# A change to a kernel

A Trainium2 kernel in Tile for eight cores. Each change is traced through the code before it is run; then its result is given, and at the end why.

## The inputs

From the reference program:

~~~python
D_MODEL = 1024
BATCH = 1
SEQ = 512
DEPTH = 1
PLE_DIM = 256
D_MIX = D_MODEL
CONV_CH = D_MIX // 2
CONV_GROUPS = 8
CONV_WIDTH = 31
ATTN_WIDTH = D_MIX - CONV_CH
HEAD_DIM = 64
N_HEADS = ATTN_WIDTH // HEAD_DIM
ROT_DIM = HEAD_DIM // 4
ROPE_THETA = 500000.0
MOBA_BLOCK = 256
MOBA_TOPK = 3
Q_CHUNK = 16
N_GROUPS = 4
EXPERTS_PER_GROUP = 8
N_EXPERTS = N_GROUPS * EXPERTS_PER_GROUP
TOPK_IN_GROUP = 2
D_EXPERT = D_MODEL // 4
IN_COLS = 2 * CONV_CH + 3 * ATTN_WIDTH
EPS = 1e-6
kernel_name = 'hymba_conformer_moba_hmoe_block'
_drawn_inputs = setup_float32
def setup_float32(seed: int = 0) -> dict:
    key = jax.random.key(0)
    ks = jax.random.split(key, 24)
    f32 = jnp.float32
    nrm = lambda k, shape, s: jax.random.normal(k, shape, f32) * s
    L = DEPTH
    return {
        'x': nrm(ks[0], (BATCH, SEQ, D_MODEL), 1.0),
        'p': nrm(ks[1], (DEPTH, BATCH, SEQ, PLE_DIM), 1.0),
        'g_mix': 1.0 + nrm(ks[2], (L, D_MODEL), 0.02),
        'w_in': nrm(ks[3], (L, D_MODEL, IN_COLS), D_MODEL ** -0.5),
        'w_dw': nrm(ks[4], (L, CONV_WIDTH, CONV_CH), CONV_WIDTH ** -0.5),
        'b_dw': nrm(ks[5], (L, CONV_CH), 0.02),
        'conv_ln_g': 1.0 + nrm(ks[6], (L, CONV_CH), 0.02),
        'conv_ln_b': nrm(ks[7], (L, CONV_CH), 0.02),
        'beta_conv': 1.0 + nrm(ks[8], (L, CONV_CH), 0.02),
        'beta_attn': 1.0 + nrm(ks[9], (L, ATTN_WIDTH), 0.02),
        'w_out': nrm(ks[10], (L, D_MIX, D_MODEL), D_MIX ** -0.5),
        'g_ffn': 1.0 + nrm(ks[11], (L, D_MODEL), 0.02),
        'w_group': nrm(ks[12], (L, D_MODEL, N_GROUPS), D_MODEL ** -0.5),
        'b_group': nrm(ks[13], (L, N_GROUPS), 0.01),
        'w_erouter': nrm(ks[14], (L, N_GROUPS, D_MODEL, EXPERTS_PER_GROUP), D_MODEL ** -0.5),
        'b_erouter': nrm(ks[15], (L, N_GROUPS, EXPERTS_PER_GROUP), 0.01),
        'w_gate': nrm(ks[16], (L, N_EXPERTS, D_MODEL, D_EXPERT), D_MODEL ** -0.5),
        'w_up': nrm(ks[17], (L, N_EXPERTS, D_MODEL, D_EXPERT), D_MODEL ** -0.5),
        'w_down': nrm(ks[18], (L, N_EXPERTS, D_EXPERT, D_MODEL), D_EXPERT ** -0.5),
        'g_ple': 1.0 + nrm(ks[19], (L, D_MODEL), 0.02),
        'w_ple_gate': nrm(ks[20], (L, D_MODEL, D_MODEL), D_MODEL ** -0.5),
        'b_ple_gate': nrm(ks[21], (L, D_MODEL), 0.02),
        'w_ple_proj': nrm(ks[22], (L, PLE_DIM, D_MODEL), PLE_DIM ** -0.5),
        'g_final': 1.0 + nrm(ks[23], (D_MODEL,), 0.02),
    }
def setup_float32(seed=0):
    import zlib
    import numpy as np
    out = dict(_drawn_inputs(seed))
    spreads = {}
    factors = {'conv_ln_g': 10.525,
     'conv_ln_b': 11.102,
     'beta_conv': 11.3,
     'beta_attn': 10.546,
     'b_group': 31.334,
     'b_erouter': 34.079,
     'g_ple': 64.0,
     'b_ple_gate': 64.0,
     'g_final': 8.495,
     'g_ffn': 4.983}
    for name, (base, spread) in spreads.items():
        noise = np.random.default_rng([zlib.crc32(name.encode()), seed]).standard_normal(out[name].shape)
        drawn = base * np.exp(spread * noise) if base else spread * noise
        out[name] = __import__('jax').numpy.asarray(drawn.astype(out[name].dtype))
    for name, factor in factors.items():
        out[name] = (out[name] * factor).astype(out[name].dtype)
    return out
def setup_inputs():
    return {k: jnp.asarray(v).astype(jnp.bfloat16) for k, v in setup_float32(0).items()}
~~~

## The kernel

This version passes the check below. Parts that the changes do not touch are left out, as marked.

~~~python
import numpy as np
import concourse.bass as bass
from concourse import mybir
F32 = mybir.dt.float32
BF = mybir.dt.bfloat16
H16 = mybir.dt.float16
ALU = mybir.AluOpType
AF = mybir.ActivationFunctionType
AX = mybir.AxisListType
PE_T, ACT_T, DVE_T = mybir.EngineType.PE, mybir.EngineType.Activation, mybir.EngineType.DVE
CORES = ("core_a", "core_b", "hbm")
def input_shard_spec():
    return {
        "p": (None, None, CORES, None),
        "w_dw": (None, None, CORES),
        "b_dw": (None, CORES),
    }
def _rope_tables():
    pos = np.arange(512, dtype=np.float32)
    inv = np.power(np.float32(500000.0), -np.arange(0, 16, 2, dtype=np.float32) / 16)
    ang = pos[:, None] * inv[None, :]
    c, s = np.cos(ang).T, np.sin(ang).T
    C = np.ones((80, 512), np.float32)
    S = np.zeros((80, 512), np.float32)
    for b in (0, 64):
        C[b:b + 8] = c
        C[b + 8:b + 16] = c
        S[b:b + 8] = -s
        S[b + 8:b + 16] = s
    C[0:64] *= 0.125
    S[0:64] *= 0.125
    return np.stack([C, S], 1).astype(np.float16)
def kernel(tc, ins, outs):
    nc = tc.nc
    from contextlib import ExitStack
    with ExitStack() as es:
        sb = es.enter_context(tc.sbuf_pool(name="sb", bufs=1))
        tm = es.enter_context(tc.sbuf_pool(name="tm", bufs=8))
        with tc.manual_schedule():
# ... lines 40 to 46 stand in the diff
        for n in [n for n in pools if n in ("bank", "dbl", "sgl")][::-1]:
            pools.pop(n).release()
        for n, b in bufs.items():
            pools[n] = tc.alloc_tile_pool(name=n, bufs=b, space=bass.MemoryType.PSUM, reuse_waits="tile")
    psum(bank=8)
    def T(shape, dt, name, **k):
        if name in TMP:
            return tm.tile(shape, dt, name=name, tag="t")
        if name in EARLY:
            if "ea" not in pools:
                pools["ea"] = tc.alloc_tile_pool(name="ea", bufs=1)
            return pools["ea"].tile(shape, dt, name=name, **k)
        if name in LATE:
            if "la" not in pools:
                pools["ea"].release()
                pools["la"] = tc.alloc_tile_pool(name="la", bufs=1, reuse_waits="tile")
            return pools["la"].tile(shape, dt, name=name, **k)
        return sb.tile(shape, dt, name=name, **k)
    def P(shape=(128, 512), dt=F32, name="bank"):
        pool = pools["bank"] if "bank" in pools else pools["sgl"]
        return pool.tile(list(shape), dt, name=name, tag="bank")
    def D():
        return pools["dbl"].tile([128, 4, 256], F32, name="dbl", tag="dbl")
    V, S, G, PE, SY = nc.vector, nc.scalar, nc.gpsimd, nc.tensor, nc.sync
    out = outs[0]
    yr = T([128, 4, 64], H16, "yr")
    ar = T([128, 4, 64], H16, "ar")
# ... lines 74 to 82 stand in the diff
def _main(tc, nc, ins, out, T, P, D, psum, V, S, G, PE, SY, cc, yr, ar, hr, ge, er, fr):
    sems = cc.sems
    x = ins["x"][0]
    xa = T([128, 4, 1024], BF, "xa")
    xv = x.rearrange("(t p) d -> p t d", p=128)
    for t in range(4):
        SY.dma_start(out=xa[:, t, :], in_=xv[:, t, :])
    prB = T([32, 64], BF, "prB")
    S.dma_start(out=prB[0:31, :], in_=ins["w_dw"][0])
    S.dma_start(out=prB[31:32, :], in_=ins["b_dw"][:, :])
    pcol = T([128, 5, 8], BF, "pcol")
    def pload(i, n, eng=SY):
        src = ins[n][0] if len(ins[n].shape) == 2 else ins[n][:]
        eng.dma_start(out=pcol[:, i, :], in_=src.rearrange("(p k) -> p k", k=8))
    pload(0, "g_mix", S)
    pid = nc.sync.partition_id()
    wi = T([128, 8, 5, 64], BF, "wi")
    wv = ins["w_in"][0].rearrange("(p k) (c n) -> p k c n", k=8, c=5)
    for c in (0, 1, 2, 3, 4):
        SY.dma_start(out=wi[:, :, c, :], in_=wv[:, :, c, bass.ds(pid * 64, 64)])
    tab = T([80, 2, 512], H16, "tab")
    SY.dma_start(out=tab[:], in_=nc.inline_tensor(_rope_tables(), "rope")[:, :, :])
    ccol = T([128, 4, 4], BF, "ccol")
    for i, n in enumerate(("conv_ln_g", "conv_ln_b", "beta_conv", "beta_attn")):
        SY.dma_start(out=ccol[:, i, :], in_=ins[n][0].rearrange("(p a) -> p a", a=4))
    xo = T([64, 1024], BF, "xo")
    SY.dma_start(out=xo[:], in_=x[bass.ds(pid * 64, 64), :])
    po = T([64, 256], BF, "po")
    SY.dma_start(out=po[:], in_=ins["p"][0, 0])
    wo = T([128, 8, 1024], BF, "wo")
    wov = ins["w_out"][0].rearrange("(h p a) d -> h p a d", h=2, a=4)
    SY.dma_start(out=wo[:, 0:4], in_=wov[0])
    wr = T([128, 4, 8, 8], BF, "wr")
    SY.dma_start(out=wr[:], in_=ins["w_erouter"][0].rearrange("g (p k) e -> p g k e", k=8))
    wrg = T([128, 8, 4], BF, "wrg")
    SY.dma_start(out=wrg[:], in_=ins["w_group"][0].rearrange("(p k) g -> p k g", k=8))
    for i, n in ((1, "g_ffn"), (2, "g_ple"), (3, "g_final"), (4, "b_ple_gate")):
        pload(i, n)
    brow = T([1, 36], BF, "brow")
    SY.dma_start(out=brow[:, 0:4], in_=ins["b_group"][:, :])
    SY.dma_start(out=brow[:, 4:36], in_=ins["b_erouter"][:, :, :].rearrange("o g e -> o (g e)"))
    wg = T([128, 4, 8, 256], BF, "wg")
    wu = T([128, 4, 8, 256], BF, "wu")
    wd = T([128, 4, 2, 1024], BF, "wd")
    wpg = T([128, 8, 1024], BF, "wpg")
    wpp = T([128, 2, 1024], BF, "wpp")
    def load_e(dst, n, es):
        k = dst.shape[2]
        for e in es:
            w = ins[n][0, bass.ds(pid + 8 * e, 1)]
            SY.dma_start(out=dst[:, e], in_=w.rearrange("o (p k) n -> p (o k) n" if k == 8 else "o (k p) n -> p (o k) n", k=k))
# ... lines 134 to 139 stand in the diff
                    pattern=[[-1, 128]], channel_multiplier=1)
    wz = T([128, 512], BF, "wz")
    V.memset(wz[:], 0.0)
    onesf = T([128, 128], F32, "onesf")
    V.memset(onesf[:], 1.0)
    onesb = T([128, 1], BF, "onesb")
    V.memset(onesb[:], 1.0)
    mhalf = T([128, 4], F32, "mhalf")
    V.memset(mhalf[:], -0.5)
    scr1 = T([128, 1], F32, "scr1")
    G.tensor_tensor(scr1[:], onesf[:, 0:1], mhalf[:, 0:1], op=ALU.pow)
    idb = T([128, 128], BF, "idb")
    V.tensor_copy(idb[:], ident[:])
    idh = T([128, 128], H16, "idh")
    V.tensor_copy(idh[:], ident[:])
    perm = T([128, 80], H16, "perm")
    V.memset(perm[:], 0.0)
    for b in (0, 64):
        V.tensor_copy(perm[:, b:b + 8], idh[:, b + 8:b + 16])
        V.tensor_copy(perm[:, b + 8:b + 16], idh[:, b:b + 8])
    cmask = T([128, 128], BF, "cmask")
    G.memset(cmask[:], 0.0)
    G.affine_select(out=cmask[:], in_=cmask[:], compare_op=ALU.is_ge, fill=-1e30, base=0,
                    pattern=[[-1, 128]], channel_multiplier=1)
    U2 = T([128, 286], H16, "U2")
    V.memset(U2[0:64, 0:30], 0.0)
    scr2 = T([128, 1], F32, "scr2")
    S.activation(scr2[:], mhalf[:, 0:1], AF.Exp)
    def warm(n, w=512):
        b = P()
        for _ in range(n):
            PE.matmul(b[:, 0:w], wz[:, 0:128], wz[:, 0:w], start=True, stop=True)
    warm(5)
    wdw = T([128, 32], F32, "wdw")
    pB_ps = P([64, 32], BF)
    PE.transpose(pB_ps[:], prB[:], idb[0:32, 0:32])
    V.tensor_copy(wdw[0:64], pB_ps[:])
    S.copy(wdw[64:128], pB_ps[:])
    warm(6)
    dg = T([128, 31, 128], H16, "dg")
    def diag(j, eng):
        eng.tensor_scalar(dg[:, j, :], (ident if eng is G else idh)[:], wdw[:, j:j + 1], 0.5, op0=ALU.mult, op1=ALU.mult)
    gmf = T([128, 8], F32, "gmf")
    V.tensor_copy(gmf[:], pcol[:, 0, :])
    for j in range(0, 4):
        diag(j, G)
# ... lines 186 to 193 left out
    def sq_act(t, c0, c1, col):
        S.activation(junk[0][:, c0:c1], xa[:, t, c0:c1], AF.Square, scale=1.0 / 32, accum_out=ssq[:, col:col + 1])
    def sq_dve(t, c0, c1, col):
        V.scalar_tensor_tensor(junk[1][:, c0:c1], xa[:, t, c0:c1], 1.0 / 1024, xa[:, t, c0:c1], op0=ALU.mult, op1=ALU.mult, accum_out=ssq[:, col:col + 1])
    def norm_pow(t):
        if t == 3:
            G.tensor_scalar(ssq[:, t:t + 1], ssq[:, t:t + 1], ssq[:, 4:5], 1e-6, op0=ALU.add, op1=ALU.add)
        else:
            G.tensor_scalar(ssq[:, t:t + 1], ssq[:, t:t + 1], 1e-6, None, op0=ALU.add)
        G.tensor_tensor(rstd[:, t:t + 1], ssq[:, t:t + 1], mhalf[:, 0:1], op=ALU.pow)
    def norm_d(t):
        drs[t] = T([128, 128], H16, f"dr{t}")
        V.tensor_scalar(drs[t][:], idh[:], rstd[:, t:t + 1], None, op0=ALU.mult)
    tps = {}
    def norm_tr(t):
        xk = xa[:, t, :].rearrange("p (m k) -> p k m", k=8)
        for h in range(2):
            tp = P([128, 4, 128])
            for k in range(4):
                PE.matmul(tp[:, k, :], xk[:, h * 4 + k, :], drs[t][:], start=True, stop=True)
            tps[t, h] = tp
    def norm_e(t, h, eng):
        cs = slice(t * 128, (t + 1) * 128)
        tp = tps[t, h]
        if eng is V:
            V.tensor_tensor(hT[:, 4 * h:4 * h + 4, cs], tp[:], pcol[:, 0, 4 * h:4 * h + 4].unsqueeze(2).to_broadcast([128, 4, 128]), op=ALU.mult)
        else:
            for k in range(4):
                S.activation(hT[:, 4 * h + k, cs], tp[:, k, :], AF.Copy, scale=gmf[:, 4 * h + k:4 * h + k + 1])
# ... lines 223 to 249 left out
    for j in range(4, 16):
        diag(j, G)
# ... lines 252 to 256 left out
    p_ag = P()
# ... lines 258 to 260 left out
    S.activation(th[:], p_ag[64:128], AF.Tanh, scale=0.5)
    p_qk = P()
    proj(p_qk, 128, 256, 0, 512)
    V.scalar_tensor_tensor(U2[0:64, 30:286], th[:, 0:256], 1.0, p_ag[0:64, 0:256], op0=ALU.add, op1=ALU.mult)
    V.scalar_tensor_tensor(U2[64:128, 0:286], th[:, 226:512], 1.0, p_ag[0:64, 226:512], op0=ALU.add, op1=ALU.mult)
    qkr = T([128, 512], H16, "qkr")
    S.copy(qkr[:], p_qk[:])
# ... lines 268 to 271 left out
    p_v = P([128, 4, 64])
# ... lines 273 to 276 left out
    S.copy(vt[:], p_v[:])
    S.copy(kT[:], qkr[64:128])
    V.tensor_tensor(t1[:], qkr[0:80], tab[:, 0, :], op=ALU.mult)
    p_y = P([128, 256])
    p_rt = P([80, 512])
# ... lines 282 to 285 left out
    V.tensor_tensor(t2[:], p_rt[:], tab[:, 1, :], op=ALU.mult)
    V.tensor_tensor(kT[0:16], t1[64:80], t2[64:80], op=ALU.add)
    V.tensor_tensor(qT[:], t1[0:64], t2[0:64], op=ALU.add)
    ys = T([64, 512], H16, "ys")
    S.activation(ys[:, 0:256], p_y[0:64], AF.Identity, bias=wdw[0:64, 31:32])
    S.activation(ys[:, 256:512], p_y[64:128], AF.Identity, bias=wdw[64:128, 31:32])
    cc.remote_dma_broadcast_einops(yr[:], ys[:].rearrange_multi_partition("(b a) t -> b a t", a=4), remote_sem=sems[0], rearrange="R b a (S f) -> S (R b) a f")
    onesh = T([128, 128], H16, "onesh")
    V.memset(onesh[:], 1.0 / 512)
    iota = T([128, 256], H16, "iota")
    G.iota(iota[:], pattern=[[1, 256]], base=1, channel_multiplier=0, allow_small_or_imprecise_dtypes=True)
    ltri = T([128, 128], BF, "ltri")
    G.memset(ltri[:], 1.0)
    G.affine_select(out=ltri[:], in_=ltri[:], compare_op=ALU.is_gt, fill=0.0, base=0,
                    pattern=[[1, 128]], channel_multiplier=-1)
    wrf = T([128, 8, 36], F32, "wrf")
    G.tensor_tensor(wrf[:, :, 0:4], wrg[:], pcol[:, 1, :].unsqueeze(2).to_broadcast([128, 8, 4]), op=ALU.mult)
    for g in range(4):
        G.tensor_tensor(wrf[:, :, 4 + 8 * g:12 + 8 * g], wr[:, g], pcol[:, 1, :].unsqueeze(2).to_broadcast([128, 8, 8]), op=ALU.mult)
    bf_ = T([1, 36], F32, "bf_")
    G.tensor_copy(bf_[:], brow[:])
    bsel = T([128, 16], BF, "bsel")
    onesq = T([128, 128], BF, "onesq")
    G.memset(onesq[:], 1.0)
# ... lines 310 to 313 left out
    for i in (3, 2, 1, 0):
        W = (i + 1) * 128
        s = P()
        PE.matmul(s[:, 0:W], qT[:, i * 128:W], kT[:, 0:W], start=True, stop=False)
        PE.matmul(s[:, i * 128:W], idb[:], cmask[:], start=False, stop=True)
        sps[i] = s
    def a_max(i):
        W = (i + 1) * 128
        V.tensor_reduce(nm[:, i:i + 1], sps[i][:, 0:W], axis=AX.X, op=ALU.max, negate=True)
    def a_exp(i):
        W = (i + 1) * 128
        prs[i] = T([128, W], H16, f"pr{i}")
        S.activation(prs[i][:], sps[i][:, 0:W], AF.Exp, bias=nm[:, i:i + 1], accum_out=rs[:, i:i + 1])
    def a_rec(i):
        V.reciprocal(rs[:, i:i + 1], rs[:, i:i + 1])
        dns[i] = T([128, 128], H16, f"dr{i}")
        V.tensor_scalar(dns[i][:], idh[:], rs[:, i:i + 1], None, op0=ALU.mult)
    def a_tr(i, act):
        tp = P([128, 4, 128])
        for j in range(i + 1):
            PE.matmul(tp[:, j, :], prs[i][:, j * 128:(j + 1) * 128], dns[i][:], start=True, stop=True)
        dst = PT[:, 0:i + 1, i * 128:(i + 1) * 128]
        if act:
            S.copy(dst, tp[:, 0:i + 1, :])
        else:
            V.tensor_copy(dst, tp[:, 0:i + 1, :])
    def bcn(t, n):
        return t.unsqueeze(1).to_broadcast([t.shape[0], n, 64])
    def stat(sq, n, dst_ps, ones):
        for r in range(n):
            PE.matmul(dst_ps, sq[:, r, :], ones, start=(r == 0), stop=(r == n - 1))
    def rpow(pp, n, eps, name):
        m = T([64, 1], F32, name + "m")
        V.tensor_scalar(m[:], pp, 1.0 / n, eps, op0=ALU.mult, op1=ALU.add)
        r = T([64, 1], F32, name + "r")
        G.tensor_tensor(r[:], m[:], mhalf[0:64, 0:1], op=ALU.pow)
        return r
    def bcast(r, K, name):
        d = T([64, 64], F32, name + "d")
        V.tensor_scalar(d[:], ident[0:64, 0:64], r[:], None, op0=ALU.mult)
        b = P([K, 64])
        PE.matmul(b[:], onesf[0:64, 0:K], d[:], start=True, stop=True)
# ... lines 356 to 361 stand in the diff
    a_max(1)
    a_rec(3)
    a_exp(2)
    a_max(0)
    a_exp(1)
    a_exp(0)
    xoT = T([128, 8, 64], F32, "xoT")
    xok = xo[:].rearrange("p (m k) -> p k m", k=8)
# ... lines 370 to 405 stand in the diff
    V.scalar_tensor_tensor(cu[:], tz[:], 1.0, z[:], op0=ALU.add, op1=ALU.mult)
    csq = T([128, 4, 64], BF, "csq")
# ... lines 408 to 413 stand in the diff
    def wout(h, d0, d1, p_x):
        for d in range(d0, d1):
            for r in range(4):
# ... lines 417 to 435 stand in the diff
    for k in range(2):
        PE.transpose(tpp[:, k, :], po[:, k * 128:(k + 1) * 128], idb[0:64, 0:64])
    PE.matmul(p_b[:], onesf[0:1, 0:64], bf_[:], start=True, stop=True)
# ... lines 439 to 458 stand in the diff
    S.activation(sq2[:], x2[:], AF.Square)
# ... lines 460 to 470 stand in the diff
    tp2 = [P([64, 4, 128], BF) for _ in range(2)]
    for k in range(8):
        PE.transpose(tp2[k // 4][:, k % 4, :], x2g[:, k, :], idb[:])
    def h2_out(h):
        S.activation(h2[h][:], tp2[h][:], AF.Copy, scale=r2[:])
    def h2_send(h):
        cc.remote_dma_broadcast_einops(hr[h][:], h2[h][:].rearrange("p k f -> p (k f)").rearrange_multi_partition("(b a) f -> b a f", a=4), remote_sem=sems[2 if h == 0 else 9], repeat="R b a f -> S (R b) a f")
    h2_out(0)
    h2_send(0)
    lg = T([64, 36], F32, "lg")
    V.scalar_tensor_tensor(lg[:], p_l[:], r2[:], bb[:], op0=ALU.mult, op1=ALU.add)
    gneg = T([64, 1], F32, "gneg")
    V.tensor_reduce(gneg[:], lg[:, 0:4], axis=AX.X, op=ALU.max, negate=True)
    gex = T([64, 4], F32, "gex")
    gsum = T([64, 1], F32, "gsum")
    S.activation(gex[:], lg[:, 0:4], AF.Exp, bias=gneg[:], accum_out=gsum[:])
    h2_out(1)
    gm = T([64, 4], F32, "gm")
    V.tensor_scalar(gm[:], lg[:, 0:4], gneg[:], 0.0, op0=ALU.add, op1=ALU.is_lt)
    em = T([64, 4, 8], F32, "em")
    V.scalar_tensor_tensor(em[:], gm[:].unsqueeze(2).to_broadcast([64, 4, 8]), -1e30,
                           lg[:, 4:36].rearrange("p (g e) -> p g e", g=4), op0=ALU.mult, op1=ALU.add)
    emf = em[:].rearrange("p g e -> p (g e)")
    top = T([64, 8], F32, "top")
    V.max(top[:], emf)
    nt = T([64, 1], F32, "nt")
    V.tensor_scalar(nt[:], top[:, 0:1], -1.0, None, op0=ALU.mult)
    ex = T([64, 32], F32, "ex")
    S.activation(ex[:], emf, AF.Exp, bias=nt[:])
    den = T([64, 1], F32, "den")
    V.scalar_tensor_tensor(ex[:], emf, top[:, 1:2], ex[:], op0=ALU.is_ge, op1=ALU.mult, accum_out=den[:])
    V.tensor_tensor(den[:], den[:], gsum[:], op=ALU.mult)
    V.reciprocal(den[:], den[:])
    gt = T([64, 8, 4], H16, "gt")
# ... lines 505 to 510 stand in the diff
    V.tensor_scalar(mk[:], ge[:], 0.0, None, op0=ALU.is_gt)
# ... lines 512 to 519 stand in the diff
    for a in range(4):
        PE.matmul(prank[:], ltri[:], mk[:, a, :].unsqueeze(1).to_broadcast([128, 4, 4]), start=(a == 0), stop=False)
    for a in range(3):
        PE.matmul(prank[:, a + 1:4, :], idb[:], mk[:, a, :].unsqueeze(1).to_broadcast([128, 3 - a, 4]), start=False, stop=(a == 2))
    pcnt = P([128, 8])
    PE.matmul(pcnt[:], onesq[:], wz[:, 0:8], start=True, stop=False)
    PE.matmul(pcnt[:, 0:4], onesq[:], msum[:], start=False, stop=False)
    for e in range(3):
        PE.matmul(pcnt[:, 5 + e:8], onesq[:], msum[:, e:e + 1].to_broadcast([128, 3 - e]), start=False, stop=(e == 2))
    rank = T([128, 4, 4], F32, "rank")
    V.scalar_tensor_tensor(rank[:], prank[:], 1.0, mk[:], op0=ALU.add, op1=ALU.mult)
    cnt = T([1, 8], mybir.dt.int32, "cnt")
    V.tensor_scalar(cnt[:, 0:4], pcnt[0:1, 0:4], 1.0, float(CAP), op0=ALU.max, op1=ALU.min)
    V.tensor_scalar(cnt[:, 4:8], pcnt[0:1, 4:8], float(SLOTS), None, op0=ALU.min)
    pcnt_s = T([128, 8], F32, "pcnt_s")
    V.tensor_copy(pcnt_s[:], pcnt[:])
    why = "the counts are clamped to this range on DVE"
    n_pe = nc.values_load_multi_w_load_instructions(cnt[0:1, 0:4], engines=[PE_T], min_val=1, max_val=CAP, skip_runtime_bounds_check_because=why)[1]
    n_ev = nc.values_load_multi_w_load_instructions(cnt[0:1, 0:4], engines=[ACT_T], min_val=1, max_val=CAP, skip_runtime_bounds_check_because=why)[1]
    o_ev = nc.values_load_multi_w_load_instructions(cnt[0:1, 4:8], engines=[DVE_T], min_val=0, max_val=SLOTS, skip_runtime_bounds_check_because=why)[1]
    def shp(eng, r, step, num, n):
        eng.move_shape([eng.shape_register(r)], [[(step, num), (1, n)]])
    se = [T([128, 4, CAP], BF, f"se{i}") for i in range(4)]
    def mk_sel(e):
        for a in range(4):
            V.tensor_scalar(se[e][:, a, :], iota[:, 0:CAP], rank[:, a, e:e + 1], None, op0=ALU.is_equal)
    mk_sel(0)
# ... lines 547 to 566 stand in the diff
        b = D()
        for k in range(4):
            for a in range(4):
                PE.matmul(sreg(b[:, k, 0:CAP], PE, e), hr[h][:, a, k * 128:(k + 1) * 128], sreg(se[e][:, a, :], PE, e), start=(a == 0), stop=(a == 3))
        S.activation(sreg(hg[e % 2][:, 4 * h:4 * h + 4, 0:CAP], S, e), sreg(b[:, :, 0:CAP], S, e), AF.Copy)
    def expert(e):
        b = D()
        for m in range(4):
            w = wg if m < 2 else wu
            for k in range(8):
                PE.matmul(sreg(b[:, m, 0:CAP], PE, e), w[:, e, k, (m % 2) * 128:(m % 2 + 1) * 128], sreg(hg[e % 2][:, k, 0:CAP], PE, e), start=(k == 0), stop=(k == 7))
        t, g, h = tg[e % 2], gu[e % 2], hd[e % 2]
        shp(S, 4, 256, 2, n_ev[e])
        S.activation(sreg(t[:, :, 0:CAP], S, 4), sreg(b[:, 0:2, 0:CAP], S, 4), AF.Tanh, scale=0.5)
        S.activation(sreg(g[:, :, 0:CAP], S, e), sreg(b[:, :, 0:CAP], S, e), AF.Copy)
        V.scalar_tensor_tensor(t[:, :, 0:CAP], t[:, :, 0:CAP], 1.0, g[:, 0:2, 0:CAP], op0=ALU.add, op1=ALU.mult)
        V.tensor_tensor(h[:, :, 0:CAP], t[:, :, 0:CAP], g[:, 2:4, 0:CAP], op=ALU.mult)
    def down(e):
        h_ = hd[e % 2]
        for h in range(2):
            b = D()
            for c in range(4):
                d = 4 * h + c
                for m in range(2):
                    PE.matmul(sreg(b[:, c, 0:CAP], PE, e), wd[:, e, m, d * 128:(d + 1) * 128], sreg(h_[:, m, 0:CAP], PE, e), start=(m == 0), stop=(m == 1))
            S.activation(sreg(yt[:, 4 * h:4 * h + 4, 0:CAP], S, e), sreg(b[:, :, 0:CAP], S, e), AF.Copy, scale=0.5)
        V.tensor_copy(yT[:, :, bass.ds(o_ev[e], CAP)], yt[:, :, 0:CAP])
    cc.wait_inc(sems[2], 16, acquire=[hr[0][:]])
    gather(0, 0)
    mk_sel(1)
    gather(1, 0)
    cc.wait_inc(sems[9], 16, acquire=[hr[1][:]])
# ... lines 599 to 602 left out
    expert(0)
    ocol = T([128, 4], F32, "ocol")
    V.tensor_copy(ocol[:], pcnt_s[:, 4:8])
    pk = T([128, 4, 4], F32, "pk")
    V.tensor_tensor(pk[:], mk[:], ocol[:].unsqueeze(1).to_broadcast([128, 4, 4]), op=ALU.mult)
    V.tensor_tensor(pk[:], pk[:], rank[:], op=ALU.add)
    pos = T([128, 4], F32, "pos")
    V.tensor_reduce(pos[:], pk[:], axis=AX.X, op=ALU.add)
    gtok = T([128, 4], F32, "gtok")
    V.tensor_reduce(gtok[:], ge[:], axis=AX.X, op=ALU.add)
    seg = T([128, 4, SLOTS], BF, "seg")
    for a in range(4):
        V.tensor_scalar(seg[:, a, :], iota[:], pos[:, a:a + 1], gtok[:, a:a + 1], op0=ALU.is_equal, op1=ALU.mult)
    gather(2, 0)
    gather(2, 1)
    expert(1)
    down(0)
    gather(3, 0)
    gather(3, 1)
    expert(2)
    down(1)
    sT = T([128, 2, 4, 128], BF, "sT")
    def sel_t(src, s_):
        b = P([128, 4, 128], BF)
        for a in range(4):
            PE.transpose(b[:, a, :], src[:, a, s_ * 128:(s_ + 1) * 128], idb[:])
        V.tensor_copy(sT[:, s_], b[:])
    sel_t(seg, 0)
    expert(3)
    down(2)
    sel_t(seg, 1)
# ... lines 634 to 639 stand in the diff
            PE.transpose(b[:, d, :], yT[:, d, s_ * 128:(s_ + 1) * 128], idb[:])
        if s_:
            V.tensor_copy(yb[:, s_, :], b[:].rearrange("p a b -> p (a b)"))
        else:
            S.copy(yb[:, s_, :], b[:].rearrange("p a b -> p (a b)"))
    for a in range(4):
        for h in range(2):
            b = P()
            for r in range(2):
                PE.matmul(b[:], sT[:, r, a, :], yb[:, r, h * 512:(h + 1) * 512], start=(r == 0), stop=(r == 1 and h == 0))
            if h:
                PE.matmul(b[:], idb[:], ysds[a][:, 512:1024], start=False, stop=True)
                S.copy(ysds[a][:, 512:1024], b[:])
            else:
                V.tensor_tensor(ysds[a][:, 0:512], b[:], ysds[a][:, 0:512], op=ALU.add)
        cc.remote_dma_broadcast_einops(er[a][:], ysds[a][:].rearrange_multi_partition("(S b) f -> S b f", S=8), remote_sem=sems[4 + a], rearrange="R S b f -> S (R b) f")
    p_pp = P([128, 8, 64])
    for d in range(8):
        for k in range(2):
# ... lines 659 to 664 stand in the diff
        cc.wait_inc(sems[4 + a], 16, acquire=[er[a][:]])
        for k in range(8):
# ... lines 667 to 711 stand in the diff
~~~

## The check

Each version is built for the chip and then run in the instruction-level simulator with its race detector on. The run must end, and the outputs must be finite and agree with the reference within bounds. A version can fail by a data race, a semaphore race, a deadlock, NaN or inf, wrong values, a read of memory that it has not written, or a refusal by the build. The simulator fills memory that was never written with NaN and refuses most reads of bytes that still belong to an earlier tile. Tile gives a tile its slot at its first write; tiles of one tag take their slots in the order in which the code first writes them, while other ready work may be reordered; a deadlock over slots is found when the kernel is built.

## Change 1, to the kernel above

~~~diff
--- before.py
+++ after.py
@@ -40,7 +40,7 @@
             _body(tc, nc, ins, outs, sb, tm)
 TMP = {"t1", "t2", "th", "yc", "ysq", "z", "tz", "cu", "csq", "asq", "sq2", "sq3", "lt", "sq4", "x4g", "x2g", }
 EARLY = {"wo", "xa", "wi", "qkr", "hT", "dg", "tab", "junk0", "junk1", "PT", "pr0", "pr1", "pr2", "pr3", "U2", "dr0", "dr1", "dr2", "dr3"}
-LATE = {"yT", "hg0", "hg1", "yt", "tg0", "tg1", "gu0", "gu1", "hd0", "hd1", "se0", "se1", "se2", "se3", "seg", "sT", "yb", "ysd0", "ysd1", "ysd2", "ysd3", "x3", "x4", "fo", "x3g"}
+LATE = {"yT", "hg0", "hg1", "yt", "tg0", "tg1", "gu0", "gu1", "hd0", "hd1", "se0", "se1", "se2", "se3", "seg", "sex", "sT", "yb", "ysd0", "ysd1", "ysd2", "ysd3", "x3", "x4", "fo", "x3g"}
 def _body(tc, nc, ins, outs, sb, tm):
     pools = {}
     def psum(**bufs):
@@ -74,9 +74,9 @@
     hr = [T([128, 4, 512], BF, f"hr{i}") for i in range(2)]
     ge = T([128, 4, 4], H16, "ge")
     er = [T([128, 1024], BF, f"er{i}") for i in range(4)]
-    fr = T([64, 8, 1024], BF, "fr")
-    shared = [t[:] for t in (yr, ar, *hr, ge, *er, fr)]
-    with tc.collective(replica_groups=[list(range(8))], shared_outs=shared, sems=10) as cc:
+    fr = [T([128, 1024], BF, f"fr{i}") for i in range(4)]
+    shared = [t[:] for t in (yr, ar, *hr, ge, *er, *fr)]
+    with tc.collective(replica_groups=[list(range(8))], shared_outs=shared, sems=13) as cc:
         _main(tc, nc, ins, out, T, P, D, psum, V, S, G, PE, SY, cc, yr, ar, hr, ge, er, fr)
     psum()
     pools["la"].release()
@@ -134,6 +134,7 @@
     def hold(dst):
         V.memset(dst, 0.0)
     SY.dma_start(out=wo[:, 4:8], in_=wov[1])
+    load_e(wg, "w_gate", range(3))
     ident = T([128, 128], F32, "ident")
     G.memset(ident[:], 0.0)
     G.affine_select(out=ident[:], in_=ident[:], compare_op=ALU.not_equal, fill=1.0, base=0,
@@ -356,6 +357,8 @@
         return b
     def ccolb(i):
         return ccol[:, i, :].unsqueeze(2).to_broadcast([128, 4, 64])
+    def fl(t):
+        return t[:].rearrange("p a b -> p (a b)")
     a_max(3)
     a_max(2)
     a_exp(3)
@@ -370,36 +373,38 @@
     tpx = P([128, 8, 64], BF)
     for k in range(8):
         PE.transpose(tpx[:, k, :], xok[:, k, :], idb[0:64, 0:64])
+    cc.wait_inc(sems[0], 16, acquire=[yr[:]])
+    pmn = P([128, 64])
+    for r in range(4):
+        PE.matmul(pmn[:], onesh[:], yr[:, r, :], start=(r == 0), stop=(r == 3))
+    yc = T([128, 4, 64], F32, "yc")
+    V.tensor_tensor(yc[:], yr[:], bcn(pmn[:], 4), op=ALU.subtract)
+    hold(wg[0:1, 3, 0, 0:1])
+    load_e(wg, "w_gate", (3,))
+    load_e(wu, "w_up", (0, 1))
+    ysq = T([128, 4, 64], BF, "ysq")
+    S.activation(ysq[:], yc[:], AF.Square)
     a_tr(3, False)
     a_rec(2)
-    cc.wait_inc(sems[0], 16, acquire=[yr[:]])
-    pmn = P([128, 64])
+    pv_ = P([64, 1])
+    stat(ysq, 4, pv_[:], onesb[:])
     a_tr(2, True)
-    for r in range(4):
-        PE.matmul(pmn[:], onesh[:], yr[:, r, :], start=(r == 0), stop=(r == 3))
+    lr = rpow(pv_[:], 512, 1e-6, "lr")
     a_rec(1)
     a_rec(0)
-    yc = T([128, 4, 64], F32, "yc")
-    V.tensor_tensor(yc[:], yr[:], bcn(pmn[:], 4), op=ALU.subtract)
-    ysq = T([128, 4, 64], BF, "ysq")
-    S.activation(ysq[:], yc[:], AF.Square)
+    V.tensor_tensor(yc[:], yc[:], ccolb(0), op=ALU.mult)
     a_tr(1, False)
     a_tr(0, True)
-    pv_ = P([64, 1])
-    stat(ysq, 4, pv_[:], onesb[:])
-    lr = rpow(pv_[:], 512, 1e-6, "lr")
+    lrb = bcast(lr, 128, "lr_")
     p_o = P([64, 512])
     for j in range(4):
         PE.matmul(p_o[:, j * 128:512], vt[:, j, :], PT[:, j, j * 128:512], start=(j == 0), stop=(j == 3))
+    z = T([128, 4, 64], F32, "z")
+    V.tensor_tensor(z[:], yc[:], bcn(lrb[:], 4), op=ALU.mult)
+    V.tensor_tensor(z[:], z[:], ccolb(1), op=ALU.add)
     at = T([64, 512], H16, "at")
     S.copy(at[:], p_o[:])
     cc.remote_dma_broadcast_einops(ar[:], at[:].rearrange_multi_partition("(b a) t -> b a t", a=4), remote_sem=sems[1], rearrange="R b a (S f) -> S (R b) a f")
-    S.copy(xoT[:], tpx[:])
-    V.tensor_tensor(yc[:], yc[:], ccolb(0), op=ALU.mult)
-    lrb = bcast(lr, 128, "lr_")
-    z = T([128, 4, 64], F32, "z")
-    V.tensor_tensor(z[:], yc[:], bcn(lrb[:], 4), op=ALU.mult)
-    V.tensor_tensor(z[:], z[:], ccolb(1), op=ALU.add)
     tz = T([128, 4, 64], F32, "tz")
     S.activation(tz[:], z[:], AF.Tanh, scale=0.5)
     cu = T([128, 4, 64], F32, "cu")
@@ -408,6 +413,7 @@
     S.activation(csq[:], cu[:], AF.Square, scale=0.5)
     mix = T([128, 8, 64], H16, "mix")
     V.scalar_tensor_tensor(mix[:, 0:4], cu[:], 0.5, ccolb(2), op0=ALU.mult, op1=ALU.mult)
+    S.copy(xoT[:], tpx[:])
     pc = P([64, 1])
     stat(csq, 4, pc[:], onesb[:])
     rc = rpow(pc[:], 512, 1e-6, "rc")
@@ -417,19 +423,33 @@
                 w = wo[:, 4 * h + r, :].rearrange("p (m k) -> p k m", k=8)[:, d, :]
                 PE.matmul(p_x[:, d, :], w, mix[:, 4 * h + r, :], start=(r == 0), stop=(r == 3))
     pxc = P([128, 8, 64])
-    wout(0, 0, 8, pxc)
-    rcb = bcast(rc, 128, "rc_")
-    hold(wg[0:1, 0, 0, 0:1])
-    load_e(wg, "w_gate", range(4))
-    rcs = T([128, 64], F32, "rcs")
-    S.copy(rcs[:], rcb[:])
-    xc = T([128, 8, 64], F32, "xc")
-    V.tensor_tensor(xc[:], pxc[:], bcn(rcs[:], 8), op=ALU.mult)
-    V.tensor_tensor(xc[:], xc[:], xoT[:], op=ALU.add)
+    wout(0, 0, 4, pxc)
     cc.wait_inc(sems[1], 16, acquire=[ar[:]])
     asq = T([128, 4, 64], BF, "asq")
     S.activation(asq[:], ar[:], AF.Square)
     V.tensor_tensor(mix[:, 4:8], ar[:], ccolb(3), op=ALU.mult)
+    hold(wu[0:1, 2, 0, 0:1])
+    load_e(wu, "w_up", (2, 3))
+    load_e(wd, "w_down", range(4))
+    wout(0, 4, 8, pxc)
+    pa = P([64, 1])
+    stat(asq, 4, pa[:], onesb[:])
+    rcb = bcast(rc, 128, "rc_")
+    rcs = T([128, 64], F32, "rcs")
+    S.copy(rcs[:], rcb[:])
+    ra = rpow(pa[:], 512, 1e-6, "ra")
+    pxa = P([128, 8, 64])
+    wout(1, 0, 4, pxa)
+    xc = T([128, 8, 64], F32, "xc")
+    V.tensor_tensor(xc[:], pxc[:], bcn(rcs[:], 8), op=ALU.mult)
+    rab = bcast(ra, 128, "ra_")
+    rabs = T([128, 64], F32, "rabs")
+    S.copy(rabs[:], rab[:])
+    wout(1, 4, 8, pxa)
+    V.tensor_tensor(xc[:], xc[:], xoT[:], op=ALU.add)
+    x2 = T([128, 8, 64], F32, "x2")
+    V.tensor_tensor(x2[:], pxa[:], bcn(rabs[:], 8), op=ALU.mult)
+    V.tensor_tensor(x2[:], x2[:], xc[:], op=ALU.add)
     poT = T([128, 2, 64], BF, "poT")
     tpp = P([128, 2, 64], BF)
     p_b = P([64, 36])
@@ -439,20 +459,6 @@
     bb = T([64, 36], F32, "bb")
     S.copy(bb[:], p_b[:])
     S.copy(poT[:], tpp[:])
-    V.tensor_reduce(bsel[:], ident[:].rearrange("p (r b) -> p b r", r=8), axis=AX.X, op=ALU.max)
-    hold(wu[0:1, 0, 0, 0:1])
-    load_e(wu, "w_up", range(4))
-    pa = P([64, 1])
-    stat(asq, 4, pa[:], onesb[:])
-    ra = rpow(pa[:], 512, 1e-6, "ra")
-    pxa = P([128, 8, 64])
-    wout(1, 0, 8, pxa)
-    rab = bcast(ra, 128, "ra_")
-    rabs = T([128, 64], F32, "rabs")
-    S.copy(rabs[:], rab[:])
-    x2 = T([128, 8, 64], F32, "x2")
-    V.tensor_tensor(x2[:], pxa[:], bcn(rabs[:], 8), op=ALU.mult)
-    V.tensor_tensor(x2[:], x2[:], xc[:], op=ALU.add)
     def colbc(i):
         return pcol[:, i, :].unsqueeze(2).to_broadcast([128, 8, 64])
     sq2 = T([128, 8, 64], BF, "sq2")
@@ -460,11 +466,11 @@
     x2g = T([128, 8, 64], BF, "x2g")
     V.tensor_tensor(x2g[:], x2[:], colbc(1), op=ALU.mult)
     p_l = P([64, 36])
-    for k in range(4):
+    for k in range(2):
         PE.matmul(p_l[:], x2[:, k, :], wrf[:, k, :], start=(k == 0), stop=False)
     p2 = P([64, 1])
     stat(sq2, 8, p2[:], onesb[:])
-    for k in range(4, 8):
+    for k in range(2, 8):
         PE.matmul(p_l[:], x2[:, k, :], wrf[:, k, :], start=False, stop=(k == 7))
     r2 = rpow(p2[:], 1024, 1e-6, "r2")
     h2 = [T([64, 4, 128], BF, f"h2{i}") for i in range(2)]
@@ -505,6 +511,19 @@
     V.tensor_scalar(gt[:].rearrange("p s g -> p g s"), ex[:].rearrange("p (g s) -> p g s", g=4), den[:], None, op0=ALU.mult)
     cc.remote_dma_broadcast_einops(ge[:], gt[:].rearrange("p s g -> p (s g)").rearrange_multi_partition("(b a) f -> b a f", a=4), remote_sem=sems[3], rearrange="R b a (S g) -> S (R b) a g")
     h2_send(1)
+    V.tensor_reduce(bsel[:], ident[:].rearrange("p (r b) -> p b r", r=8), axis=AX.X, op=ALU.max)
+    tg = [T([128, 2, 256], BF, f"tg{i}") for i in range(2)]
+    gu = [T([128, 4, 256], BF, f"gu{i}") for i in range(2)]
+    yt = T([128, 8, 256], BF, "yt")
+    for i in range(2):
+        V.memset(tg[i][:], 0.0)
+        V.memset(gu[i][:], 0.0)
+    V.memset(yt[:], 0.0)
+    yT = T([128, 8, 512], BF, "yT")
+    G.memset(yT[:], 0.0)
+    ysds = [T([128, 1024], BF, f"ysd{a}") for a in range(4)]
+    for a in range(4):
+        G.memset(ysds[a][:], 0.0)
     cc.wait_inc(sems[3], 16, acquire=[ge[:]])
     CAP, SLOTS = 192, 256
     mk = T([128, 4, 4], BF, "mk")
@@ -512,8 +531,7 @@
     msum = T([128, 4], BF, "msum")
     with nc.allow_low_precision("counts up to 4 are exact in bf16"):
         V.tensor_reduce(msum[:], mk[:].rearrange("p a e -> p e a"), axis=AX.X, op=ALU.add)
-    hold(wd[0:1, 0, 0, 0:1])
-    load_e(wd, "w_down", range(4))
+    hold(wpg[0:1, 0, 0:1])
     SY.dma_start(out=wpg[:], in_=ins["w_ple_gate"][0].rearrange("(p k) n -> p k n", k=8))
     SY.dma_start(out=wpp[:], in_=ins["w_ple_proj"][0].rearrange("(k p) n -> p k n", p=128))
     prank = P([128, 4, 4])
@@ -547,20 +565,11 @@
     for e in range(4):
         PE.move_shape([PE.shape_register(e)], [[(1, n_pe[e])]])
         shp(S, e, 256, 4, n_ev[e])
-    ysds = [T([128, 1024], BF, f"ysd{a}") for a in range(4)]
-    for a in range(4):
-        G.memset(ysds[a][:], 0.0)
-    yT = T([128, 8, 512], BF, "yT")
-    G.memset(yT[:], 0.0)
     hg = [T([128, 8, 256], BF, f"hg{i}") for i in range(2)]
     tg = [T([128, 2, 256], BF, f"tg{i}") for i in range(2)]
     gu = [T([128, 4, 256], BF, f"gu{i}") for i in range(2)]
     hd = [T([128, 2, 256], BF, f"hd{i}") for i in range(2)]
-    yt = T([128, 8, 256], BF, "yt")
-    G.memset(yt[:], 0.0)
-    for i in range(2):
-        G.memset(tg[i][:], 0.0)
-        G.memset(gu[i][:], 0.0)
+    hd = [T([128, 2, 256], BF, f"hd{i}") for i in range(2)]
     psum(dbl=3, sgl=2)
     sreg = lambda ap, eng, r: ap.shape_from_register(eng.shape_register(r))
     def gather(e, h):
@@ -634,6 +643,85 @@
     down(3)
     psum(bank=8)
     yb = T([128, 2, 1024], BF, "yb")
+    flag = T([1, 1], F32, "flag")
+    ftot = T([1, 1], F32, "ftot")
+    iflag = T([1, 1], mybir.dt.int32, "iflag")
+    V.tensor_reduce(flag[:], pcnt_s[0:1, 0:4], axis=AX.X, op=ALU.max)
+    V.tensor_tensor(ftot[:], pcnt_s[0:1, 3:4], pcnt_s[0:1, 7:8], op=ALU.add)
+    V.tensor_scalar(ftot[:], ftot[:], float(CAP - SLOTS), None, op0=ALU.add)
+    V.tensor_tensor(flag[:], flag[:], ftot[:], op=ALU.max)
+    V.tensor_scalar(iflag[:], flag[:], float(-CAP), 0.0, op0=ALU.add, op1=ALU.max)
+    over = nc.values_load(iflag[0:1, 0:1], engines=[PE_T, ACT_T, DVE_T], min_val=0, max_val=512, skip_runtime_bounds_check_because="a clamped count of tokens")
+    with tc.If(over > 0):
+        rem = T([128, 4], F32, "rem")
+        rem2 = T([128, 4], F32, "rem2")
+        remb = T([128, 4], BF, "remb")
+        pk2 = T([128, 4, 4], F32, "pk2")
+        V.tensor_scalar(pk2[:], rank[:], float(CAP), None, op0=ALU.is_gt)
+        V.tensor_reduce(rem[:], pk2[:], axis=AX.X, op=ALU.max)
+        V.tensor_scalar(rem2[:], pos[:], float(SLOTS), None, op0=ALU.is_gt)
+        V.tensor_tensor(rem[:], rem[:], rem2[:], op=ALU.max)
+        V.tensor_copy(remb[:], rem[:])
+        pr2 = P([128, 5])
+        PE.matmul(pr2[:], onesq[:], wz[:, 0:5], start=True, stop=False)
+        for a in range(4):
+            PE.matmul(pr2[:, 0:4], ltri[:], remb[:, a:a + 1].to_broadcast([128, 4]), start=False, stop=False)
+            PE.matmul(pr2[:, 4:5], onesq[:], remb[:, a:a + 1], start=False, stop=False)
+        for a in range(3):
+            PE.matmul(pr2[:, a + 1:4], idb[:], remb[:, a:a + 1].to_broadcast([128, 3 - a]), start=False, stop=(a == 2))
+        V.scalar_tensor_tensor(rem2[:], pr2[:, 0:4], 1.0, rem[:], op0=ALU.add, op1=ALU.mult)
+        icnt = T([1, 1], mybir.dt.int32, "icnt")
+        V.tensor_copy(icnt[:], pr2[0:1, 4:5])
+        nrem = nc.values_load(icnt[0:1, 0:1], engines=[PE_T, ACT_T, DVE_T], min_val=0, max_val=512, skip_runtime_bounds_check_because="a count of tokens")
+        gebx = T([128, 4, 4], BF, "gebx")
+        V.tensor_scalar(gebx[:], ge[:], 0.5, None, op0=ALU.mult)
+        sex = T([128, 4, 128], BF, "sex")
+        sTx, hgx = yt[:, 0:4, 0:128], hg[0]
+        def extra():
+            for a in range(4):
+                V.tensor_scalar(sex[:, a, :], iota[:, 0:128], rem2[:, a:a + 1], None, op0=ALU.is_equal)
+            V.tensor_scalar(rem2[:], rem2[:], -128.0, None, op0=ALU.add)
+            for h in range(2):
+                b = P([128, 4, 128])
+                for k in range(4):
+                    for a in range(4):
+                        PE.matmul(b[:, k, :], hr[h][:, a, k * 128:(k + 1) * 128], sex[:, a, :], start=(a == 0), stop=(a == 3))
+                S.copy(hgx[:, 4 * h:4 * h + 4, 0:128], b[:])
+            b = P([128, 4, 128], BF)
+            for a in range(4):
+                PE.transpose(b[:, a, :], sex[:, a, :], idb[:])
+            S.copy(sTx, b[:])
+            py = [P(), P()]
+            for e in range(4):
+                w_ = P([128, 128])
+                for a in range(4):
+                    PE.matmul(w_[:], gebx[:, a, e:e + 1].to_broadcast([128, 128]), sex[:, a, :], start=(a == 0), stop=(a == 3))
+                b = P([128, 4, 128])
+                for m in range(4):
+                    w = wg if m < 2 else wu
+                    for k in range(8):
+                        PE.matmul(b[:, m, :], w[:, e, k, (m % 2) * 128:(m % 2 + 1) * 128], hgx[:, k, 0:128], start=(k == 0), stop=(k == 7))
+                t, g, h_ = tg[0][:, :, 0:128], gu[0][:, :, 0:128], hd[0][:, :, 0:128]
+                S.activation(t, b[:, 0:2], AF.Tanh, scale=0.5)
+                S.copy(g, b[:])
+                V.scalar_tensor_tensor(t, t, 1.0, g[:, 0:2], op0=ALU.add, op1=ALU.mult)
+                V.tensor_tensor(t, t, g[:, 2:4], op=ALU.mult)
+                V.tensor_tensor(h_, t, w_[:].unsqueeze(1).to_broadcast([128, 2, 128]), op=ALU.mult)
+                for h in range(2):
+                    for m in range(2):
+                        PE.matmul(py[h][:], h_[:, m, :], wd[:, e, m, h * 512:(h + 1) * 512], start=(e == 0 and m == 0), stop=(e == 3 and m == 1))
+            for h in range(2):
+                S.copy(yb[:, 0, h * 512:(h + 1) * 512], py[h][:])
+            for a in range(4):
+                for h in range(2):
+                    b = P()
+                    PE.matmul(b[:], sTx[:, a, :], yb[:, 0, h * 512:(h + 1) * 512], start=True, stop=True)
+                    V.tensor_tensor(ysds[a][:, h * 512:(h + 1) * 512], b[:], ysds[a][:, h * 512:(h + 1) * 512], op=ALU.add)
+        extra()
+        with tc.If(nrem > 128):
+            extra()
+        with tc.If(nrem > 256):
+            extra()
     for s_ in range(2):
         b = P([128, 8, 128], BF)
         for d in range(8):
@@ -659,6 +747,9 @@
             PE.matmul(p_pp[:, d, :], wpp[:, k, :].rearrange("p (m k) -> p k m", k=8)[:, d, :], poT[:, k, :], start=(k == 0), stop=(k == 1))
     pp = T([128, 8, 64], F32, "pp")
     S.activation(pp[:], p_pp[:], AF.Copy, scale=0.5)
+    bhalf = T([128, 8], F32, "bhalf")
+    V.tensor_scalar(bhalf[:], pcol[:, 4, :], 0.5, None, op0=ALU.mult)
+    fo = T([64, 1024], BF, "fo")
     x3 = T([128, 8, 64], F32, "x3")
     pm = P([128, 8, 16, 4])
     for a in range(4):
@@ -667,45 +758,52 @@
             PE.matmul(pm[:, k, :, a], er[a][:].rearrange("p (m k) -> p k m", k=8)[:, k, :], bsel[:], start=True, stop=True)
     V.tensor_tensor(x3[:], pm[:].rearrange("p k b a -> p k (b a)"), x2[:], op=ALU.add)
     sq3 = T([128, 8, 64], BF, "sq3")
-    S.activation(sq3[:], x3[:], AF.Square)
     x3g = T([128, 8, 64], BF, "x3g")
     V.tensor_tensor(x3g[:], x3[:], colbc(2), op=ALU.mult)
+    S.activation(sq3[:], x3[:], AF.Square)
+    p_t = [P([128, 4, 64]) for _ in range(2)]
+    def pleg(h, ds):
+        for d in ds:
+            for k in range(8):
+                PE.matmul(p_t[h][:, d, :], wpg[:, k, :].rearrange("p (m k) -> p k m", k=8)[:, 4 * h + d, :], x3g[:, k, :], start=(k == 0), stop=(k == 7))
     p3 = P([64, 1])
+    pleg(0, (0,))
     stat(sq3, 8, p3[:], onesb[:])
     r3 = rpow(p3[:], 1024, 1e-6, "r3")
-    p_t = P([128, 8, 64])
-    for d in range(8):
-        for k in range(8):
-            PE.matmul(p_t[:, d, :], wpg[:, k, :].rearrange("p (m k) -> p k m", k=8)[:, d, :], x3g[:, k, :], start=(k == 0), stop=(k == 7))
+    pleg(0, (1, 2, 3))
+    pleg(1, (0, 1))
+    r3b = bcast(r3, 128, "r3_")
+    pleg(1, (2, 3))
+    r3s = T([128, 64], F32, "r3s")
+    S.copy(r3s[:], r3b[:])
     lt = T([128, 8, 64], F32, "lt")
-    r3b = bcast(r3, 128, "r3_")
-    r3s = T([128, 64], F32, "r3s")
-    V.tensor_copy(r3s[:], r3b[:])
-    V.tensor_tensor(lt[:], p_t[:], bcn(r3s[:], 8), op=ALU.mult)
-    V.tensor_tensor(lt[:], lt[:], colbc(4), op=ALU.add)
-    S.activation(lt[:], lt[:], AF.Tanh, scale=0.5)
-    V.scalar_tensor_tensor(lt[:], lt[:], 1.0, pp[:], op0=ALU.add, op1=ALU.mult)
     x4 = T([128, 8, 64], F32, "x4")
-    V.tensor_tensor(x4[:], x3[:], lt[:], op=ALU.add)
     sq4 = T([128, 8, 64], BF, "sq4")
-    S.activation(sq4[:], x4[:], AF.Square)
+    x4g = T([128, 8, 64], BF, "x4g")
+    hs = [slice(0, 4), slice(4, 8)]
+    for h in range(2):
+        V.tensor_tensor(lt[:, hs[h]], p_t[h][:], bcn(r3s[:], 4), op=ALU.mult)
+        for k in range(4 * h, 4 * h + 4):
+            S.activation(lt[:, k, :], lt[:, k, :], AF.Tanh, scale=0.5, bias=bhalf[:, k:k + 1])
     p4 = P([64, 1])
-    stat(sq4, 8, p4[:], onesb[:])
+    tps4 = [P([64, 512], BF) for _ in range(2)]
+    for h in range(2):
+        V.scalar_tensor_tensor(lt[:, hs[h]], lt[:, hs[h]], 1.0, pp[:, hs[h]], op0=ALU.add, op1=ALU.mult)
+        V.tensor_tensor(x4[:, hs[h]], x3[:, hs[h]], lt[:, hs[h]], op=ALU.add)
+        S.activation(sq4[:, hs[h]], x4[:, hs[h]], AF.Square)
+        for r in range(4 * h, 4 * h + 4):
+            PE.matmul(p4[:], sq4[:, r, :], onesb[:], start=(r == 0), stop=(r == 7))
     r4 = rpow(p4[:], 1024, 1e-6, "r4")
-    x4g = T([128, 8, 64], F32, "x4g")
-    V.tensor_tensor(x4g[:], x4[:], colbc(3), op=ALU.mult)
-    fo = T([64, 1024], BF, "fo")
+    for h in range(2):
+        V.tensor_tensor(x4g[:, hs[h]], x4[:, hs[h]], pcol[:, 3, hs[h]].unsqueeze(2).to_broadcast([128, 4, 64]), op=ALU.mult)
+        for k in range(4):
+            PE.transpose(tps4[h][:, k * 128:(k + 1) * 128], x4g[:, h * 4 + k, :], idb[:])
+    ov = out[0].rearrange("(r p) d -> p r d", p=64)
     fov = fo[:].rearrange("p (m k) -> p k m", k=8)
-    for h in range(2):
-        tp = P([64, 512])
-        for k in range(4):
-            PE.transpose(tp[:, k * 128:(k + 1) * 128], x4g[:, h * 4 + k, :], ident[:])
-        if h:
-            V.tensor_scalar(fov[:, 4:8, :], tp[:].rearrange("p (k m) -> p k m", k=4), r4[:], None, op0=ALU.mult)
-        else:
-            S.activation(fov[:, 0:4, :], tp[:].rearrange("p (k m) -> p k m", k=4), AF.Copy, scale=r4[:])
-    cc.remote_dma_broadcast_einops(fr[:], fo[:], remote_sem=sems[8], repeat="R p f -> S p R f")
-    cc.wait_inc(sems[8], 16, acquire=[fr[:]])
-    ov = out[0].rearrange("(r p) d -> p r d", p=64)
-    SY.dma_start(out=ov[:, 0:4, :], in_=fr[:, 0:4, :])
-    S.dma_start(out=ov[:, 4:8, :], in_=fr[:, 4:8, :])
+    S.activation(fov[:, 0:4, :], tps4[0][:].rearrange("p (k m) -> p k m", k=4), AF.Copy, scale=r4[:])
+    V.tensor_scalar(fov[:, 4:8, :], tps4[1][:].rearrange("p (k m) -> p k m", k=4), r4[:], None, op0=ALU.mult)
+    for q in range(4):
+        cc.remote_dma_broadcast_einops(fr[q][:], fo[16 * q:16 * q + 16, :], remote_sem=sems[8 if q == 0 else 9 + q], repeat="R b f -> S (R b) f")
+    for q in range(4):
+        cc.wait_inc(sems[8 if q == 0 else 9 + q], 16, acquire=[fr[q][:]])
+        (SY if q % 2 == 0 else S).dma_start(out=out[0].rearrange("(r q b) d -> q r b d", q=4, b=16)[q], in_=fr[q][:])
~~~

### Trace

1. Hunks in order.
- LATE gains "sex".
- `fr` becomes four [128,1024] tiles and `sems` goes from 10 to 13.
- `load_e(wg, "w_gate", range(3))` is issued early, without a hold.
- `fl` is a helper that is never called.
- The attention and conv lines are reordered: the wait on sems[0], `pmn` and `ysq` move up, and `S.copy(xoT[:], tpx[:])` moves down.
- `wout` is split; the wu and wd loads move up with new holds; the sems[1] wait comes earlier.
- The `p_l` split moves from 4 to 2.
- `bsel`, a set of `tg`, `gu`, `yt`, `yT`, `ysds` and their memsets now follow `h2_send(1)`.
- The wd hold becomes a wpg hold.
- The old `ysds`, `yT`, `yt` and all old memsets are removed beside `hg`. The `tg`, `gu`, `hd` lines there stay, and `hd` appears twice.
- An overflow path under `tc.If` is new.
- The tail is split in halves; `x4g` becomes BF; output leaves in four quarters.

2. Semaphores. sems[8 if q == 0 else 9 + q] gives 8, 10, 11, 12. sems[9] serves `h2_send(1)`, and 4 to 7 serve `er`. With 13 semaphores the indices 0..12 are in range, and each is awaited once at 16. No sharing arises.

3. Quarter shapes. `fo[16*q:16*q+16, :]` is [16,1024]. With R=8, "(R b)" makes 128 rows, which matches `fr[q]`. The store view `"(r q b) d -> q r b d"` has r=8, q=4, b=16: token 64r+16q+b, which is row 16q+b of core r. This matches.

4. Weight loads. wg experts 0..2 load early; expert 3 follows `hold(wg[0:1, 3, 0, 0:1])`. wu takes (0,1) and then (2,3) behind its hold, and wd takes range(4). Every expert is loaded once. wg, wu and wd are in `sb`, not in the pool that LATE reuses, so the early load overlaps no earlier tile.

5. Does the moved `xoT` copy starve PSUM? Bank tiles in write order from `tpx`: tpx, pmn, tp3, pv_, tp2, tp1, tp0, lrb, p_o. So `p_o` is the eighth after `tpx`, and `tpx` is freed only by an ACT copy that follows `S.copy(at[:], p_o[:])`. A strict ring of eight would close a cycle here. Slots come from a free pool, however: by then `pmn` is released by the `yc` subtraction, and `pv_` by `rpow`. `p_o` can take either, so there is no deadlock on that rule.

6. Conv data flow. `yc` is read by the Square into `ysq` and then overwritten by `V.tensor_tensor(yc[:], yc[:], ccolb(0)...)`; Tile orders that write after the read. `lr` precedes `bcast(lr...)`. `mix[:, 4:8]` is written before `wout(1, ...)`, `mix[:, 0:4]` before `wout(0, ...)`. `xoT` is written before `xc` adds it. All are sound.

7. Router. `p_l` starts at k==0, takes k 0,1, then k 2..7, and stops at 7. `p2` is another tile and so another bank; the groups do not disturb each other.

8. LATE pool moment. The first LATE name is now tg0, after `h2_send(1)`. That releases "ea". Its printed readers wo (in `wout`), PT and pr0..3 are all issued earlier, and `reuse_waits="tile"` orders the reuse.

9. The duplicated tiles. The first set reads `tg = [T([128, 2, 256], BF, f"tg{i}") for i in range(2)]`, `gu = ...`, then `V.memset(tg[i][:], 0.0)` and `V.memset(gu[i][:], 0.0)`. Further down the unchanged lines `tg = [T(...)...]` and `gu = [T(...)...]` run again and rebind the Python names. Does T return the same tile for the same name? T calls `pools["la"].tile(shape, dt, name=name)` each time, with no lookup; it makes a new tile. The kernel already uses one name twice in this way for dr0..3, once in `norm_d` and once in `a_rec`, with new contents. So the second tg0 is a fresh tile, which takes the one slot (bufs=1) at its first write, after the zeroed tile has been released.

10. Who writes the second set, and how much of it, before a read? The old memsets after it are deleted. In `expert(0)`, `shp(S, 4, 256, 2, n_ev[e])` sets the shape to 2 rows of n_ev. `S.activation(sreg(t[:, :, 0:CAP], S, 4), ...Tanh...)` then writes n_ev columns in each row, and `S.activation(sreg(g[:, :, 0:CAP], S, e), ...)` writes n_ev columns in each of 4 rows. The next line, `V.scalar_tensor_tensor(t[:, :, 0:CAP], t[:, :, 0:CAP], 1.0, g[:, 0:2, 0:CAP], ...)`, has a static shape and reads all 192 columns.

11. Is n_ev below 192? `cnt` is clamped to 1..CAP=192. There are 512 tokens with two experts each, 1024 slots over 32 experts, or 32 on average. Routing picks one group and two experts within it, so a skewed group bias may raise some counts, but four experts on each of eight cores cannot all reach 192: 32*192 = 6144 against 1024. On most experts columns n_ev..191 of the new `t` and `g` are therefore unwritten. With n_ev=32, columns 32..191 of tg0 hold whatever the first tg0 left: zeros in silicon, but bytes belonging to the earlier tile. The simulator refuses such a read.

12. Does any other write cover that tail? Between the rebinding and `expert(0)` the printed lines hold `psum(dbl=3, sgl=2)`, gathers and selections; lines 599 to 602 before `expert(0)` are left out, but are part of the unchanged code, which relied on the memsets now removed. The doubled `hd` is harmless: its first set is never written, and the second is written over 0:CAP by the V multiply before PE reads it. `yt` is made once and memset, and the static read `yt[:, :, 0:CAP]` is covered.

13. Remaining places. `bhalf` is written before the Tanh that takes it as bias, and equals half the bias, since scale 0.5 applies to the input alone. The bf16 `x4g` with `idb` into BF PSUM keeps the transpose dtype, as the Trainium skill's PSUM page asks of transposes. In `p4`, start is at r==0 and stop at r==7, in its own bank. The overflow path runs after expert work, so it cannot fail earlier.

14. Weighing. The certain fault is the read in `expert(0)` of tg0 and gu0 columns past n_ev: their zeroing went to the earlier tiles of the same tag. It comes on every schedule, at run time, on almost every expert. The slot question at `p_o` is only a possibility and closes under a free pool. The forecast is a refused read of stale or unwritten bytes.

Verdict before the run: it reads memory that it has not written, or goes out of bounds (chance of passing: 5 in 100).

### Result

The version read memory that it had not written, or went out of bounds.

~~~text
concourse.bass_interp.WorkerFailure: Worker process crashed during simulation: 1 (exit code 1), 2 (exit code 1), 3 (exit code 1), 4 (exit code 1), 5 (exit code 1), 6 (exit code 1), 7 (exit code 1), 8 (exit code 1)
Worker 1 raised RuntimeError: Attempt to read data for sbuf tensor tg0_916 (id: 149) accessed memory that's potentially conflicting with
- tg0_790 (line 63, id: 128)
(The other workers' errors are in this exception's `raised`, and on stderr.)
~~~

## Trying a fix

Steps 9 to 12 found this fault: tg0_790 is the tile that was zeroed, and line 63 is T's LATE return. tg0_916 (id 149) is the second tg0, read by `expert(0)` past its written columns. The repair keeps the first tg and gu, and one hd.

~~~diff
--- before.py
+++ after.py
@@ -567,7 +567,4 @@
         shp(S, e, 256, 4, n_ev[e])
     hg = [T([128, 8, 256], BF, f"hg{i}") for i in range(2)]
-    tg = [T([128, 2, 256], BF, f"tg{i}") for i in range(2)]
-    gu = [T([128, 4, 256], BF, f"gu{i}") for i in range(2)]
-    hd = [T([128, 2, 256], BF, f"hd{i}") for i in range(2)]
     hd = [T([128, 2, 256], BF, f"hd{i}") for i in range(2)]
     psum(dbl=3, sgl=2)
~~~

`expert(0)` now reads the very tiles that the early memsets zeroed over their whole width, and later experts find finite older values past their counts. No tile is added, so neither the LATE pool nor PSUM grows. The version was already built, so the slot order is likely sound. What remains unseen is everything after the first expert: the overflow arms, the bf16 `x4g`, and the four output quarters, whose semaphores and shapes check out. Chance of passing: 85 in 100.

The patched version passed the check.

The run confirms that the kernel with one `tg` list, one `gu` list and one `hd` list passes (it was not run on a chip). The patch cures the fault: the tiles that `expert` reads are those that the memsets covered. It gives up nothing of the change, since the dropped `tg` and `gu` lists only made fresh tiles in place of the zeroed ones, and the first `hd` list was never written. The pass does not show whether the arm under `over > 0` was taken.

## Why change 1 failed

The deciding rule is the check's: the simulator refuses most reads of bytes that still belong to an earlier tile, whatever values they hold. Before the change, `G.memset(tg[i][:], 0.0)` and `G.memset(gu[i][:], 0.0)` stood after the lists that `expert` uses and protected its static read.

By the code, only the checker objects: V works column by column, and PE takes `h_[:, m, 0:CAP]` through `sreg(..., PE, e)`, so the tail reaches no result (a chip was not run).

The trace in hindsight. The forecast of the trace was right. Steps 9 to 11 carry it, and the message names tg0, as step 14 ranked it.

Two remarks go too far. Step 11 speaks of unwritten columns of `t` on most experts. V writes `t[:, :, 0:CAP]` in place, so experts 2 and 3, which use tg0 and tg1 again, would find that tail of `t` written; only `g` can keep an unwritten tail there. Step 13 says that the overflow path cannot fail earlier, but a refusal by the build or a deadlock over slots in it would come before any run; the patched version keeps that path, so neither arose. Recounted: 512 × 2 = 1024 slots, 1024 / 32 = 32 on average, 32 × 192 = 6144.

Step 5 leaned on the free pool for `p_o`; the patched version keeps those lines, so no deadlock arises there. Step 12's remark on lines 599 to 602 rests on left-out lines. The semaphore, quarter and tail checks of steps 2, 3 and 13 are borne out by the pass in the simulator only.

To carry over. When a change moves tile creation and its memsets earlier, check whether a later line creates a tile of the same name and rebinds it. If one does, compare the columns written to the new tile, here through a shape register, with those that its next read covers.
